# A change to a kernel

A Trainium2 kernel in raw Bass. Each change is traced through the code before it is run; then its result is given, and at the end why.

## The inputs

From the reference program:

~~~python
D_MODEL = 1024
BATCH = 1
SEQ = 512
DEPTH = 1
ATT_HEADS = 8
ATT_HEAD_DIM = 64
ATT_WIDTH = ATT_HEADS * ATT_HEAD_DIM
ROPE_FRACTION_DIV = 4
ATT_ROPE_DIM = ATT_HEAD_DIM // ROPE_FRACTION_DIV
ROPE_THETA = 500000.0
IDX_HEADS = 4
IDX_DIM = 64
IDX_ROPE_DIM = IDX_DIM // ROPE_FRACTION_DIV
TOPK_MAX = 256
Q_BLOCK = 128
RET_HEADS = 4
RET_QK_DIM = 64
RET_V_DIM = 128
RET_QK_WIDTH = RET_HEADS * RET_QK_DIM
RET_V_WIDTH = RET_HEADS * RET_V_DIM
RET_CHUNK = 128
RET_THETA = 10000.0
MIX_WIDTH = ATT_WIDTH + RET_V_WIDTH
SPLITS = (ATT_WIDTH, ATT_WIDTH, ATT_WIDTH, ATT_WIDTH,
          IDX_HEADS * IDX_DIM, IDX_DIM, IDX_HEADS,
          RET_QK_WIDTH, RET_QK_WIDTH, RET_V_WIDTH, RET_V_WIDTH)
IN_WIDTH = 4 * ATT_WIDTH + IDX_HEADS * IDX_DIM + IDX_DIM + IDX_HEADS + 2 * RET_QK_WIDTH + 2 * RET_V_WIDTH
EPS = 1e-6
kernel_name = "hymba_dsa_retention_gated_layer"
_drawn_inputs = setup_inputs
def setup_inputs(seed: int = 0) -> dict:
    key = jax.random.key(seed)
    kx, kg, kin, kout, kf = jax.random.split(key, 5)
    x = jax.random.normal(kx, (BATCH, SEQ, D_MODEL), jnp.float32)
    norm_gain = 1.0 + 0.02 * jax.random.normal(kg, (DEPTH, D_MODEL), jnp.float32)
    w_in = jax.random.normal(kin, (DEPTH, D_MODEL, IN_WIDTH), jnp.float32) * (D_MODEL ** -0.5)
    w_out = jax.random.normal(kout, (DEPTH, MIX_WIDTH, D_MODEL), jnp.float32) * (MIX_WIDTH ** -0.5)
    final_gain = 1.0 + 0.02 * jax.random.normal(kf, (D_MODEL,), jnp.float32)
    return {"x": x, "norm_gain": norm_gain, "w_in": w_in, "w_out": w_out, "final_gain": final_gain}
def setup_inputs(seed=0):
    import zlib
    import numpy as np
    out = dict(_drawn_inputs(seed))
    spreads = {}
    factors = {'norm_gain': 2.987, 'final_gain': 2.874}
    for name, (base, spread) in spreads.items():
        noise = np.random.default_rng([zlib.crc32(name.encode()), seed]).standard_normal(out[name].shape)
        drawn = base * np.exp(spread * noise) if base else spread * noise
        out[name] = __import__('jax').numpy.asarray(drawn.astype(out[name].dtype))
    for name, factor in factors.items():
        out[name] = (out[name] * factor).astype(out[name].dtype)
    return out
~~~

## The kernel

This version passes the check below. Parts that the changes do not touch are left out, as marked.

~~~python
from contextlib import ExitStack
import numpy as np
import concourse.bass as bass
from concourse import mybir
F32 = mybir.dt.float32
F32R = mybir.dt.float32r
ALU = mybir.AluOpType
ACT = mybir.ActivationFunctionType
P = 128
SEQ, D_MODEL = 512, 1024
MT = SEQ // P
KT = D_MODEL // P
HEADS, HD = 8, 64
ATT_W = HEADS * HD
IDX_HEADS, IDX_DIM = 4, 64
ROPE_HALF = HD // 4 // 2
ROPE_THETA = 500000.0
TOPK = min(256, SEQ // 4)
RH, RQK, RV = 4, 64, 128
RET_THETA = 10000.0
RET_HALF = RQK // 2
# ... lines 22 to 24 left out
NEVER = -2e38
IDX_W = IDX_HEADS * IDX_DIM + IDX_DIM + IDX_HEADS
BASE = 4 * ATT_W
# ... lines 28 to 35 stand in the diff
KH = KT // 2
KQ = 2
QS = KT // KQ
UNITS = QS * (NCH + OUT_CH)
RAW, RING = 3, 6
GROUPS = NCH * MT
OUT_PIECES = [(m, n * CW, CW) for n in range(OUT_CH) for m in range(MT)]
# ... lines 43 to 53 stand in the diff
TAB_WIDTHS = [("att_cos", MT * ROPE_HALF), ("att_sin", MT * 2 * ROPE_HALF),
              ("ret_cos", MT * RET_HALF), ("ret_sin", MT * 2 * RET_HALF), ("decay", RH * P),
              ("xi", 2 * P), ("zeta", RH), ("g_chunk", 2), ("causal", P)]
TAB, TAB_W = {}, 0
# ... lines 58 to 62 left out
NORM = KT
FIRST_ROW = SEQ + IDX_W
def tables():
    t = np.zeros((P, TAB_W), np.float32)
    def put(name, a):
        lo, hi = TAB[name]
# ... lines 69 to 99 left out
        src = w_in[0]
    else:
        c0, w, src = CW * (c - NCH), CW, w_out[0]
# ... lines 103 to 108 left out
def steps_before_mix(m):
    return min(STEPS, GROUPS - 2 + m - ATT0)
# ... lines 111 to 115 left out
def rounds_at(slot):
    done = 0
    for g in range(TOPK0, slot + 1):
        n = min(4 if g <= 9 else 3 if g <= 17 else 2, ROUNDS * (MT - 1) - done)
        done += n
    return range(done - n, done) if slot >= TOPK0 else range(0)
# ... lines 122 to 126 left out
def hymba_layer(nc, x, w_in, w_out, final_gain, table, first, out):
    with ExitStack() as ctx:
        def sb(name, shape, dt=F32):
            return ctx.enter_context(nc.sbuf_tensor(name, shape, dt))
# ... lines 131 to 134 left out
        ident = ident_t[:, :]
        xT_hi = sb("xT_hi", [P, KT, SEQ], F32R)
        xT_lo = sb("xT_lo", [P, KT, SEQ], F32R)
# ... lines 138 to 144 left out
        qT = sb("qT", [P, PAIRS, SEQ])
        with nc.sbuf_tensor("idx_z", [P, MT, IDX_ROW], F32) as idx_z:
# ... lines 147 to 153 left out
        v_att = sb("v_att", [P, MT, ATT_W])
        v_ret = sb("v_ret", [P, MT, RH * RV])
        kz = sb("kz", [P, MT, RH * RQK])
        zt = sb("zt", [P, 2, CW])
        keys = [None] + [sb(f"keys{b}", [P, (b + 1) * P]) for b in range(1, MT)]
        top8 = sb("top8", [P, 8])
        work = sb("work", [P, 4, SEQ])
# ... lines 161 to 166 stand in the diff
                   for k in range(KT) for lo in [(NORM if k < KH else 0) + (k % KH) * FIRST_ROW]]
        xT_raw = [t[:, 0:SEQ] for t in first_k]
        x_rows = [v_ret[:, 0:2, :], v_ret[:, 2:4, :], v_att[:, 0:2, :], v_att[:, 2:4, :]]
        x_rows = [t.rearrange("p a c -> p (a c)") for t in x_rows]
        th = sb("th", [P, CW])
        tmp = sb("tmp", [P, CW])
        rope_a, rope_b = th, tmp
# ... lines 174 to 179 stand in the diff
        ssq, rstd, half_rstd = small[:, 8:12], small[:, 12:16], small[:, 16:20]
# ... lines 181 to 187 stand in the diff
        x_again = retT[:, 0:4, :]
        fgain = retT[:, 4:6, :].rearrange("p a c -> p (a c)")
        bank = [ctx.enter_context(nc.psum_tensor(f"bank{i}", [P, 512], F32)) for i in range(8)]
        proj_ps, score_ps, trans_ps, att_ps, mid_ps = bank[0:2], bank[2:4], bank[4:6], bank[6], bank[7]
        idx_ps = bank[2:6]
        def sems(names):
            return [sem(n) for n in names.split()]
        tab_early_in, tab_in, fgain_in, left_stored, right_stored = sems(
            "tab_early_in tab_in fgain_in left_stored right_stored")
        first0_in, first1_in = sems("first0_in first1_in")
# ... lines 198 to 201 left out
        warm_up_zero, ident_zero, ident_done, warmed, minus_half_done = sems(
            "warm_up_zero ident_zero ident_done warmed minus_half_done")
        xhi_done, xlo_done, whi_first, wlo_first = sems("xhi_done xlo_done whi_first wlo_first")
        sq_even, sq_odd, rstd_done, hrstd_done = sems("sq_even sq_odd rstd_done hrstd_done")
        whi_done, wlo_done, w_used, proj_done, z_done, z_scaled = sems(
            "whi_done wlo_done w_used proj_done z_done z_scaled")
        rope_step, rope_done, t_done, t_evac, qx_done = sems("rope_step rope_done t_done t_evac qx_done")
        idx_lo_done, idx_mm, relu_done, score_step, round_step, mask_done = sems(
# ... lines 210 to 218 stand in the diff
        mixT_mm, mixhi_done, mixlo_done = sems("mixT_mm mixhi_done mixlo_done")
        h_part, h_added, h_gained, h_sq, h_step, left_ready, right_ready = sems(
            "h_part h_added h_gained h_sq h_step left_ready right_ready")
        def T(name):
            lo, hi = TAB[name]
# ... lines 224 to 230 left out
        def raw_unit(u):
            w = unit_source(u, w_in, w_out)[1]
            if u < QS:
                lo = (NORM if KQ * u < KH else 0) + KQ * u % KH * FIRST_ROW
# ... lines 235 to 241 left out
        def cols(b):
            return (b + 1) * P
        @block.sync
        def _(sp):
# ... lines 246 to 254 left out
            for u in range(1, QS):
                lo = KQ * u % KH * FIRST_ROW + (NORM if KQ * u < KH else 0)
# ... lines 257 to 286 left out
        def _(pe):
# ... lines 288 to 290 left out
            def first_products(u, kk):
# ... lines 292 to 305 left out
                for m in range(MT):
                    o, t = z_bank(m)[:, 0:IDX_W], slice(m * P, (m + 1) * P)
                    pe.matmul(o, xT_hi[:, k, t], split_unit(w_lo, u)[:, kk, :], start=False, stop=False)
                    mm = pe.matmul(o, xT_lo[:, k, t], split_unit(w_hi, u)[:, kk, :], start=False, stop=False)
                return mm
            def last_products(u, m):
                o, t = z_bank(m)[:, 0:IDX_W], slice(m * P, (m + 1) * P)
                for kk in range(KQ):
# ... lines 314 to 316 left out
                    mm = pe.matmul(o, xT_lo[:, k, t], split_unit(w_hi, u)[:, kk, :], start=False, stop=k == KT - 1)
                mm.then_inc(proj_done, 1)
            def proj(g, q):
                if g < GROUPS:
                    c, m, c0, w = g // MT, g % MT, 0, CHUNKS[g // MT][2]
                else:
                    m, c0, w = OUT_PIECES[g - GROUPS]
                    c, c0 = NCH + c0 // CW, c0 % CW
                u = QS * c + q
# ... lines 326 to 337 stand in the diff
                        pe.wait_ge(mixlo_done, 2 * (m + 1))
                pe.wait_ge(wlo_done, u + 1)
                o = proj_ps[g % 2][:, 0:w]
                hi = w_hi[:, u % RING, :].rearrange("p (k c) -> p k c", k=KQ)
                lo = w_lo[:, u % RING, :].rearrange("p (k c) -> p k c", k=KQ)
                for kk in range(KQ):
# ... lines 344 to 349 stand in the diff
                if q == QS - 1:
                    mm.then_inc(proj_done, 1)
                elif m == MT - 1:
                    mm.then_inc(w_used, 1)
            def transpose_group(g):
                i = transposed(g)
                if i is None:
                    return
# ... lines 358 to 363 stand in the diff
                    mm = pe.transpose(mid_ps[:, j * P:(j + 1) * P], zt[:, g % 2, j * P:(j + 1) * P], ident)
                mm.then_inc(t_done, 1)
            def transpose_index(m):
# ... lines 367 to 369 left out
                for j in range(3):
                    mm = pe.transpose(idx_t_ps(m)[:, j * P:(j + 1) * P], idx_z[:, m, j * P:(j + 1) * P], ident)
                mm.then_inc(t_done, 1)
            def index_logits(b):
                if b == 1:
                    pe.wait_ge(idx_lo_done, MT)
                for h in range(IDX_HEADS):
                    n = IDX_HEADS * (b - 1) + h
                    if n >= IDX_HEADS:
                        pe.wait_ge(relu_done, n - IDX_HEADS + 1)
                    else:
                        pe.wait_ge(z_done, MT)
# ... lines 382 to 407 stand in the diff
            def scores(s):
                b, p = s // PAIRS, s % PAIRS
                pe.wait_ge(klo_done, MT)
                pe.wait_ge(q_lo_done, b + 1)
                pe.wait_ge(q_rest_done, b + 1)
                for hh in range(2):
# ... lines 414 to 419 left out
                    pe.matmul(o, q_lh[:, h, :], k_stack[:, h, 0:cols(b)], start=False, stop=True).then_inc(qk_done, 1)
            def ret_scores(n):
                pe.wait_ge(t_evac, 4 * MT)
                pe.wait_ge(q_padded, 2 * (n + 1))
                if n >= 1:
                    pe.wait_ge(y_ret_psum, n)
                for p in range(2):
                    mm = pe.matmul(mid_ps[:, 2 * p * P:2 * (p + 1) * P], krT[:, p, n * P:(n + 1) * P],
                                   q_pad[:, p, :, :], start=True, stop=True)
                mm.then_inc(st_mm, 1)
            def ret_kv(n):
                pe.wait_ge(st_evac, n + 1)
                for h in range(RH):
                    r = 64 * (h % 2)
                    mm = pe.matmul(mid_ps[r:r + 64, (h // 2) * RV:(h // 2 + 1) * RV],
                                   kz[:, n, h * RQK:(h + 1) * RQK], v_ret[:, n, h * RV:(h + 1) * RV],
                                   start=True, stop=True)
                mm.then_inc(kv_mm, 1)
            def ret_out(n):
                pe.wait_ge(st_evac, n + 1)
                pe.wait_ge(state_step, RH * min(n + 1, MT - 1))
                for p in range(2):
                    if n:
                        pe.matmul(mid_ps[:, 2 * p * RV:2 * (p + 1) * RV], qxT[:, p, n * P:(n + 1) * P],
                                  state[:, (n - 1) % 2, p, :], start=True, stop=False)
                    for h in (2 * p, 2 * p + 1):
                        mm = pe.matmul(mid_ps[:, h * RV:(h + 1) * RV], st_sb[:, h * P:(h + 1) * P],
# ... lines 447 to 462 stand in the diff
            pe.wait_ge(xlo_done, KT)
            pe.wait_ge(wlo_done, QS)
            for m in range(MT):
                last_products(QS - 1, m)
            for g in range(MT, GROUPS + OUT_GROUPS):
# ... lines 468 to 472 left out
                if g >= RET0 + 1 and (g - RET0) % 2 == 1 and (g - RET0) // 2 < MT - 1:
                    ret_kv((g - RET0) // 2)
                if 0 <= g - (GROUPS - 1) < MT:
# ... lines 476 to 481 stand in the diff
                proj(g, 3)
                if g == MT + 1:
                    transpose_index(2)
                    transpose_index(3)
                retention = RET0 <= g < RET0 + 2 * MT
# ... lines 487 to 500 left out
        def _(act):
# ... lines 502 to 526 left out
            act.activation(split_unit(w_hi, 0)[:, 1, :], raw_unit(0)[:, 1, :], ACT.Copy).then_inc(whi_done, 1)
# ... lines 528 to 532 left out
            def project_out(g):
                c, m = g // MT, g % MT
                act.wait_ge(proj_done, g + 1)
                if c == 0:
                    k0, k1 = 4 * IDX_DIM, 5 * IDX_DIM
                    act.activation(idx_z[:, m, 0:k1], z_bank(g)[:, 0:k1], ACT.Copy)
                    act.activation(idx_z[:, m, k1:IDX_ROW], z_bank(g)[:, k0:IDX_W], ACT.Copy).then_inc(z_done, 1)
                    return
                if c == 1 and m % 2 == 0:
                    act.wait_ge(hrstd_done, m // 2 + 1)
                src = z_bank(g)
                scale = rstd[:, m:m + 1]
                i = transposed(g)
                if i is not None:
                    if i >= MT + 2:
                        act.wait_ge(t_done, i - 1)
                    act.activation(zt[:, g % 2, :], src[:, :], ACT.Copy, scale=scale).then_inc(z_done, 1)
                elif c in (C_V, C_RV):
# ... lines 551 to 564 stand in the diff
                    return
                c, m = g // MT, g % MT
                t = slice(m * P, (m + 1) * P)
                act.wait_ge(t_done, i + 1)
                if c == 0:
# ... lines 570 to 573 left out
                    act.activation(idx_kh[:, t], ps[:, 2 * P:3 * P], ACT.Copy).then_inc(t_evac, 1)
                    return
                if c == 2:
# ... lines 577 to 579 left out
                    ins.then_inc(t_evac, 1)
# ... lines 581 to 583 left out
                src = mid_ps[:, :].rearrange("p (a t) -> p a t", a=4)
                dst = {1: qT, C_RQK: retT[:, 0:4, :]}[c][:, :, t]
                act.activation(dst, src, ACT.Copy).then_inc(t_evac, 1)
            def relus(b):
                for h in range(IDX_HEADS):
# ... lines 589 to 592 left out
                    act.activation(work[:, h, 0:cols(b)], idx_ps[h][:, 0:cols(b)], ACT.Relu).then_inc(relu_done, 1)
            def round_q(b, dst, r, hh):
                return act.activation(dst[r:r + 64, hh::2, :], qT[64 * hh:64 * hh + 64, :, b * P:(b + 1) * P], ACT.Copy)
            def block_q_hi(b):
                if b:
                    act.wait_ge(qk_done, HEADS * b)
# ... lines 599 to 602 left out
                round_q(b, q_lh, 64, 0).then_inc(q_rest_done, 1)
            def exps(s):
# ... lines 605 to 615 stand in the diff
                    act.wait_ge(pt_done, 2 * s + hh + 1)
                    if s >= 1:
                        act.wait_ge(pv_done, s)
                    elif hh == 0:
                        act.wait_ge(score_step, 5 * (MT - 1))
                    act.activation(probT[:, hh, 0:cols(b)], trans_ps[hh][:, 0:cols(b)], ACT.Copy).then_inc(pt_evac, 1)
            def ret_squares(n):
                act.wait_ge(ret_mm, n + 1)
                if n == 0:
                    act.wait_ge(warmed, 1)
                for h in range(RH):
                    if h == 0 and n:
                        act.wait_ge(ret_step, 3 * n)
                        act.wait_ge(ret_sq, RH * n)
# ... lines 630 to 640 stand in the diff
            square_x(0)
            project_out(1)
# ... lines 643 to 647 left out
            for g in range(MT, GROUPS + OUT_GROUPS):
                for u in splits_at(g):
                    split_hi(u)
                if 0 <= g - (GROUPS - 1) < MT:
                    mix_hi(g - (GROUPS - 1))
                if g == MT + 1:
                    transposed_out(0)
                    transposed_out(1)
                if g >= MT + 2:
# ... lines 657 to 662 stand in the diff
                    transposed_out(2)
                    transposed_out(3)
                if 0 <= g - ATT0 - 1 < STEPS:
                    probT_out(g - ATT0 - 1)
                next_block = block_split_at(g)
                if next_block is not None:
                    block_q_hi(next_block)
                if 0 <= g - ATT0 < STEPS:
# ... lines 671 to 676 stand in the diff
                    i = g - GROUPS
                    act.wait_ge(h_added, i + 1)
                    if i:
                        act.wait_ge(h_sq, i)
                    else:
                        act.wait_ge(ret_sq, RH * MT)
# ... lines 683 to 685 left out
                    act.activation(junk[:, 0:w], x_again[:, tile % 4, c0:c0 + w], ACT.Square,
                                   scale=D_MODEL ** -0.5, accum_out=out_ms[:, i:i + 1]).then_inc(h_sq, 1)
                    if complete:
# ... lines 689 to 691 left out
                        act.activation(right, right, ACT.Copy, scale=out_rstd[:, m:m + 1]).then_inc(right_ready, 1)
# ... lines 693 to 695 left out
        def _(pool):
            step = 0
            def xi_times_q(m):
                t = slice(m * P, (m + 1) * P)
                pool.wait_ge(t_evac, 3 * MT + m + 1)
# ... lines 701 to 730 left out
            for pair in range(2):
# ... lines 732 to 741 left out
                for s in range(2):
# ... lines 743 to 746 left out
                    last = chain(pool.tensor_tensor(tb[:, :, :, here], z[:, :, :, there], sin[:, :, :, here], ALU.mult))
                pool.wait_ge(rope_step, last)
                pool.tensor_tensor(z[:, :, :, 0:2 * ROPE_HALF], ta, tb, ALU.add).then_inc(rope_done, 2)
            for g in range(MT, GROUPS):
# ... lines 751 to 754 left out
                ret = c == C_RQK
                heads = 8
                half = RET_HALF if ret else ROPE_HALF
                z4 = zt[:, g % 2, 0:heads * HD].rearrange("p (h d) -> p h d", h=heads)
                z = z4[:, :, 0:2 * half].rearrange("p h (s e) -> p h s e", s=2)
                ta = rope_a[:, 0:heads * 2 * half].rearrange("p (h s e) -> p h s e", h=heads, s=2)
                tb = rope_b[:, 0:heads * 2 * half].rearrange("p (h s e) -> p h s e", h=heads, s=2)
                cos = T("ret_cos" if ret else "att_cos")[:, m * half:(m + 1) * half]
                sin = T("ret_sin" if ret else "att_sin")[:, 2 * m * half:2 * (m + 1) * half]
                cos = cos.rearrange("p (h e) -> p h e", h=1).broadcast_to([P, heads, half])
# ... lines 765 to 770 stand in the diff
                for s in range(2):
                    chain(pool.tensor_tensor(ta[:, :, s, :], z[:, :, s, :], cos, ALU.mult))
                    last = chain(pool.tensor_tensor(tb[:, :, s, :], z[:, :, 1 - s, :],
                                                    sin[:, :, s, :].broadcast_to([P, heads, half]), ALU.mult))
                pool.wait_ge(rope_step, last)
                add = pool.tensor_tensor(z, ta, tb, ALU.add)
                if c in (1, 2):
                    add.then_inc(rope_done, 1)
                    continue
                last = chain(add)
                pool.wait_ge(rope_step, last)
                pool.tensor_tensor(kz[:, m, :].rearrange("p (h d) -> p h d", h=RH), z4[:, RH:2 * RH, :],
                                   T("zeta").rearrange("p (h d) -> p h d", d=1).broadcast_to([P, RH, RQK]),
                                   ALU.mult).then_inc(rope_done, 1)
# ... lines 785 to 821 left out
        def _(dve):
# ... lines 823 to 888 left out
            def index_scores(b):
                dve.wait_ge(z_scaled, b + 1)
                for h in range(IDX_HEADS):
                    dve.wait_ge(relu_done, IDX_HEADS * (b - 1) + h + 1)
                    src, w = work[:, h, 0:cols(b)], w_idx[:, b, h:h + 1]
# ... lines 894 to 904 left out
            def topk_round(r):
                b = 1 + r // ROUNDS
                dve.wait_ge(round_step, 2 * r) if r else None
                dve.wait_ge(score_step, 5 * b)
                dve.max(top8[:, :], keys[b][:, :]).then_inc(round_step, 1)
                dve.wait_ge(round_step, 2 * r + 1)
                dve.match_replace(keys[b][:, :], top8[:, :], keys[b][:, :], TAKEN).then_inc(round_step, 1)
                if r % ROUNDS == ROUNDS - 1:
                    dve.wait_ge(round_step, 2 * r + 2)
                    dve.tensor_scalar(keys[b][:, :], keys[b][:, :], NEVER, MASKED, ALU.is_gt, ALU.mult).then_inc(mask_done, 1)
            def masked_max(s):
                b = s // PAIRS
                dve.wait_ge(mask_done, b) if b else None
                if s:
                    dve.wait_ge(negmax_done, s)
                    dve.wait_ge(exp_done, 2 * s)
                for hh in range(2):
                    dve.wait_ge(qk_done, 2 * s + hh + 1)
                    if s:
                        dve.wait_ge(pt_done, 2 * s + hh - 1)
                    if b == 0:
                        mask, o = T("causal"), prob[:, hh, 0:P]
                    else:
                        mask, o = keys[b][:, :], prob[:, hh, 0:cols(b)]
                    dve.tensor_tensor_reduce(out=o, in0=score_ps[hh][:, 0:cols(b)], in1=mask, scale=1.0, scalar=TAKEN,
                                             op0=ALU.add, op1=ALU.max, accum_out=row_max[:, hh:hh + 1]).then_inc(max_done, 1)
# ... lines 931 to 973 stand in the diff
                    dve.wait_ge(ret_mm, n)
                dve.tensor_tensor(st_sb[:, :], mid_ps[:, :], T("decay"), ALU.mult).then_inc(st_evac, 1)
            def next_state(n):
                dve.wait_ge(kv_mm, n + 1)
                if n:
                    dve.wait_ge(state_step, RH * n)
# ... lines 980 to 983 left out
                for h in range(RH):
# ... lines 985 to 989 left out
                    else:
                        ins = dve.scalar_tensor_tensor(out=state[r, n % 2, p, w], in0=state[r, (n - 1) % 2, p, w],
                                                       scalar=T("g_chunk")[r, p:p + 1], in1=kv,
                                                       op0=ALU.mult, op1=ALU.add)
# ... lines 994 to 1016 stand in the diff
                h = x_again[:, tile % 4, c0:c0 + width]
                dve.wait_ge(proj_done, GROUPS + i + 1)
                dve.wait_ge(again_in[tile % 4], 16 * (tile // 4 + 1))
                dve.tensor_tensor(h, proj_ps[i % 2][:, 0:width], h, ALU.add).then_inc(h_added, 1)
                dve.wait_ge(h_added, i + 1)
                dve.wait_ge(fgain_in, 16)
                if i == 0:
                    dve.wait_ge(qk_done, 2 * STEPS)
                dve.tensor_tensor(h_out[:, m, w], h, fgain[:, w], ALU.mult).then_inc(h_gained, 1)
            def normalise(m, i):
# ... lines 1027 to 1029 left out
                dve.tensor_scalar(h_out[:, m, w], h_out[:, m, w], out_rstd[:, m:m + 1], None, ALU.mult).then_inc(left_ready, 1)
            for g in range(MT, GROUPS + OUT_GROUPS):
# ... lines 1032 to 1036 left out
                if 0 <= g - 2 - 2 * MT < MT:
                    key_lo(g - 2 - 2 * MT)
                if g >= RET0 + 1 and (g - RET0) % 2 == 1 and (g - RET0) // 2 < MT - 1:
# ... lines 1040 to 1047 stand in the diff
                    if c0 + w == D_MODEL:
# ... lines 1049 to 1066 stand in the diff
def kernel(**inputs):
    import concourse.bacc as bacc
    from concourse.bass_utils import run_bass_kernel_spmd
# ... lines 1070 to 1079 left out
~~~

## The check

Each version is built for the chip and then run in the instruction-level simulator with its race detector on. The run must end, and the outputs must be finite and agree with the reference within bounds. A version can fail by a data race, a semaphore race, a deadlock, NaN or inf, wrong values, a read of memory that it has not written, or a refusal by the build. The simulator fills memory that was never written with NaN and refuses most reads of bytes that still belong to an earlier tile. The race detector takes semaphore waits and drains, with what follows from them, as order. Queue order serves between TensorE's matmuls and transposes, except in the row-tile case below; on another engine it does not order a compute instruction's write after an earlier compute instruction's read, whatever the distance. It also counts as data races, when nothing orders them, two engines on one PSUM bank and 32-partition quadrant, reads included; two matmuls from different row tiles of one tiling mode into one bank and quadrant; and two Pool instructions in which different Q7 cores both read or both write the same 16 partitions, the cores being counted from each operand's start partition. A wait on an engine's compute instruction covers its earlier compute instructions. Most reads of SBUF or PSUM bytes last written under another tensor's name are refused, padding included.

## Change 1, to the kernel above

~~~diff
--- before.py
+++ after.py
@@ -28,8 +28,8 @@
 CHUNKS = [("idx", BASE, IDX_W), ("q", 0, ATT_W), ("k", ATT_W, ATT_W), ("v", 2 * ATT_W, ATT_W),
           ("ret_qk", BASE + IDX_W, 2 * RH * RQK),
           ("ret_v", BASE + IDX_W + 2 * RH * RQK, RH * RV),
-          ("ret_gate", BASE + IDX_W + 2 * RH * RQK + RH * RV, RH * RV),
-          ("att_gate", 3 * ATT_W, ATT_W)]
+          ("att_gate", 3 * ATT_W, ATT_W),
+          ("ret_gate", BASE + IDX_W + 2 * RH * RQK + RH * RV, RH * RV)]
 NCH = len(CHUNKS)
 CW = 512
 OUT_CH = D_MODEL // CW
@@ -43,11 +43,12 @@
 OUT_PIECES[-1:] = [(MT - 1, D_MODEL - CW + w, CW // 2) for w in (0, CW // 2)]
 OUT_GROUPS = len(OUT_PIECES)
 LEFT = 5 * P
-C_V, C_RQK, C_RV, C_RG, C_AG = 3, 4, 5, 6, 7
+C_V, C_RQK, C_RV, C_AG, C_RG = 3, 4, 5, 6, 7
 ATT0 = MT * C_RQK
 PAIRS = HEADS // 2
 STEPS = MT * PAIRS
-RET0 = MT * C_RG
+RET0 = MT * C_AG
+STASHED = 2
 TOPK0 = 6
 ROUNDS = TOPK // 8
 WARM_UP = 9
@@ -161,6 +162,7 @@
         prob = work[:, 0:2, :]
         probT = work[:, 2:4, :]
         mix = sb("mix", [P, MT, 2 * ATT_W])
+        attT = mix[:, :, 0:ATT_W]
         first_in = [t[:, :, :].rearrange("p m c -> p (m c)") for t in (mix, x_h)]
         gain = first_in[0][:, 0:NORM]
         first_k = [first_in[k // KH][:, lo:lo + FIRST_ROW]
@@ -174,6 +176,7 @@
         junk = sb("junk", [P, CW])
         st_sb = sb("st_sb", [P, RH * P])
         q_pad = sb("q_pad", [P, 2, 2, P])
+        half_rstd_row = sb("half_rstd_row", [P, SEQ])
         state = zt[:, :, :].rearrange("p n (a e) -> p n a e", a=2)
         small = sb("small", [P, 128])
         squares = [half.rearrange("p a c -> p (a c)") for half in (work[:, 0:2, :], work[:, 2:4, :])]
@@ -181,7 +184,7 @@
         row_max = small[:, 20:22]
         neg_max = small[:, 22:24]
         den = small[:, 24:40].rearrange("p (b h) -> p b h", b=2)
-        rden, acoef = small[:, 40:48], small[:, 48:56]
+        rden = small[:, 40:44].rearrange("p (s h) -> p s h", s=2)
         ret_ms, ret_r, rcoef = small[:, 56:60], small[:, 60:64], small[:, 64:68]
         out_ms, out_ms1, out_rstd = small[:, 92:92 + OUT_GROUPS], small[:, 76:80], small[:, 80:84]
         minus_half, ms_eps = small[:, 84:88], small[:, 88:92]
@@ -210,9 +213,11 @@
             "idx_lo_done idx_mm relu_done score_step round_step mask_done")
         klo_done, q_hi_done, q_rest_done, q_lo_done, qk_done, max_done, negmax_done, exp_done = sems(
             "klo_done q_hi_done q_rest_done q_lo_done qk_done max_done negmax_done exp_done")
-        pt_done, pt_evac, pv_done, att_step, y_att_psum, att_mixed = sems(
-            "pt_done pt_evac pv_done att_step y_att_psum att_mixed")
-        tanh_done, rgate_done, agate_psum = sems("tanh_done rgate_done agate_psum")
+        rden_done, p_scaled = sems("rden_done p_scaled")
+        pt_done, pt_evac, pv_done, y_stashed, att_mixed = sems(
+            "pt_done pt_evac pv_done y_stashed att_mixed")
+        tanh_done, rgate_done, az_done, agate_done = sems("tanh_done rgate_done az_done agate_done")
+        rstd_spread, rstd_turned, rstd_row_done = sems("rstd_spread rstd_turned rstd_row_done")
         q_pad_zeroed, q_padded = sems("q_pad_zeroed q_padded")
         state_zeroed, st_mm, st_evac, kv_mm, state_step = sems("state_zeroed st_mm st_evac kv_mm state_step")
         ret_mm, ret_sq, ret_step, y_ret_psum, ret_mixed = sems("ret_mm ret_sq ret_step y_ret_psum ret_mixed")
@@ -326,12 +331,12 @@
                 if q == 0:
                     if MT <= g < MT + 2:
                         pe.wait_ge(z_done, g - MT + 1)
-                    elif MT + 2 <= g < MT * C_RG + 2:
+                    elif MT + 2 <= g < MT * C_AG + 2:
                         pe.wait_ge(z_done, g - 1)
-                    elif MT * C_RG + 2 <= g < MT * C_AG + 2:
+                    elif MT * C_AG + 2 <= g < MT * C_RG + 2:
+                        pe.wait_ge(az_done, g - 2 - MT * C_AG + 1)
+                    elif MT * C_RG + 2 <= g < GROUPS + 2:
                         pe.wait_ge(rgate_done, g - 2 - MT * C_RG + 1)
-                    elif MT * C_AG + 2 <= g < GROUPS + 2:
-                        pe.wait_ge(agate_psum, g - 2 - MT * C_AG + 1)
                     elif g >= GROUPS + 2:
                         pe.wait_ge(h_added, g - 2 - GROUPS + 1)
                     if g >= GROUPS:
@@ -344,6 +349,12 @@
                     k = KQ * q + kk
                     xh, xl = (t[:, k, m * P:(m + 1) * P] for t in (xT_hi, xT_lo))
                     first, last = k == 0, k == KT - 1
+                    if c == C_AG:
+                        e = slice(m * P, (m + 1) * P)
+                        pe.matmul(o, hi[:, kk, e], xT_hi[:, k, :], start=first, stop=False)
+                        pe.matmul(o, lo[:, kk, e], xT_hi[:, k, :], start=False, stop=False)
+                        mm = pe.matmul(o, hi[:, kk, e], xT_lo[:, k, :], start=False, stop=last)
+                        continue
                     pe.matmul(o, xh, hi[:, kk, c0:c0 + w], start=first, stop=False)
                     pe.matmul(o, xh, lo[:, kk, c0:c0 + w], start=False, stop=False)
                     mm = pe.matmul(o, xl, hi[:, kk, c0:c0 + w], start=False, stop=last)
@@ -358,6 +369,8 @@
                 pe.wait_ge(rope_done, i + 1)
                 if i > MT:
                     pe.wait_ge(t_evac, i)
+                if i == 3 * MT:
+                    pe.wait_ge(rstd_row_done, 1)
                 if 2 * MT < i <= 3 * MT:
                     pe.wait_ge(klo_done, i - 2 * MT)
                 for j in range(4):
@@ -382,26 +395,35 @@
                     q, o = idx_q[:, h, b * P:(b + 1) * P], idx_ps[h][:, 0:cols(b)]
                     pe.matmul(o, q, idx_kh[:, 0:cols(b)], start=True, stop=False)
                     pe.matmul(o, q, idx_kl[:, 0:cols(b)], start=False, stop=True).then_inc(idx_mm, 1)
+            def turn_rstd():
+                pe.wait_ge(rstd_spread, 1)
+                pe.wait_ge(t_evac, 3 * MT)
+                pe.wait_ge(klo_done, MT)
+                for m in range(MT):
+                    mm = pe.transpose(mid_ps[:, m * P:(m + 1) * P], junk[:, m * P:(m + 1) * P], ident)
+                mm.then_inc(rstd_turned, 1)
             def values(s):
                 b, p = s // PAIRS, s % PAIRS
-                if p == 0 and b >= 1:
-                    pe.wait_ge(y_att_psum, b)
-                for hh in range(2):
-                    h = 2 * p + hh
-                    pe.wait_ge(pt_evac, 2 * s + hh + 1)
-                    for j in range(b + 1):
-                        mm = pe.matmul(att_ps[:, h * HD:(h + 1) * HD], probT[:, hh, j * P:(j + 1) * P],
-                                       v_att[:, j, h * HD:(h + 1) * HD], start=(j == 0), stop=(j == b))
+                if p == 0 and 1 <= b <= STASHED:
+                    pe.wait_ge(y_stashed, b)
+                elif p == 0 and b > STASHED:
+                    pe.wait_ge(att_mixed, b)
+                pe.wait_ge(pt_evac, 2 * s + 2)
+                for j in range(b + 1):
+                    for hh in range(2):
+                        h = 2 * p + hh
+                        mm = pe.matmul(att_ps[64 * hh:64 * hh + 64, p * P:(p + 1) * P], v_att[:, j, h * HD:(h + 1) * HD],
+                                       probT[:, hh, j * P:(j + 1) * P], start=(j == 0), stop=(j == b))
                 mm.then_inc(pv_done, 1)
             def transpose_probs(s):
                 b = s // PAIRS
                 for hh in range(2):
-                    pe.wait_ge(exp_done, 2 * s + hh + 1)
+                    pe.wait_ge(p_scaled, 2 * s + hh + 1)
                     if s >= 1:
                         pe.wait_ge(pt_evac, 2 * s + hh - 1)
                     for m in range(MT):
-                        if s == steps_before_mix(m):
-                            pe.wait_ge(mixlo_done, 2 * m + hh + 1)
+                        if hh and s == steps_before_mix(m):
+                            pe.wait_ge(mixlo_done, 2 * m + 2)
                     for j in range(b + 1):
                         mm = pe.transpose(trans_ps[hh][:, j * P:(j + 1) * P], prob[:, hh, j * P:(j + 1) * P], ident)
                     mm.then_inc(pt_done, 1)
@@ -447,16 +469,14 @@
                                        v_ret[:, n, h * RV:(h + 1) * RV], start=(n == 0), stop=(n == 0 or h % 2 == 1))
                 mm.then_inc(ret_mm, 1)
             def transpose_mix(m):
-                pe.wait_ge(att_mixed, m + 1)
                 pe.wait_ge(ret_mixed, m + 1)
                 pe.wait_ge(pt_evac, 2 * steps_before_mix(m))
-                for half in range(2):
-                    if m >= 1:
-                        pe.wait_ge(mixlo_done, 2 * (m - 1) + half + 1)
-                    for j in range(KH):
-                        e = (KH * half + j) * P
-                        mm = pe.transpose(trans_ps[half][:, j * P:(j + 1) * P], mix[:, m, e:e + P], ident)
-                    mm.then_inc(mixT_mm, 1)
+                if m >= 1:
+                    pe.wait_ge(mixlo_done, 2 * m)
+                for j in range(KH):
+                    e = ATT_W + j * P
+                    mm = pe.transpose(trans_ps[1][:, j * P:(j + 1) * P], mix[:, m, e:e + P], ident)
+                mm.then_inc(mixT_mm, 1)
             for u in range(QS - 1):
                 first_products(u, 0)
                 first_products(u, 1).then_inc(w_used, 1)
@@ -476,6 +496,8 @@
                     transpose_mix(g - (GROUPS - 1))
                 if g >= MT + 2:
                     transpose_group(g - 2)
+                if g == ATT0 - 1:
+                    turn_rstd()
                 if MT + 2 <= g <= 2 * MT:
                     index_logits(g - MT - 1)
                 proj(g, 2)
@@ -551,14 +573,18 @@
                     dst = (v_att if c == C_V else v_ret)[:, m, :]
                     act.activation(dst, src[:, :], ACT.Copy, scale=scale).then_inc(z_done, 1)
                 else:
-                    i = g - MT * C_RG
+                    i = g - MT * C_AG
                     if i > MT:
-                        act.wait_ge(agate_psum, i - MT)
+                        act.wait_ge(rgate_done, i - MT)
                     elif i:
-                        act.wait_ge(rgate_done, i)
+                        act.wait_ge(agate_done, i)
                     else:
                         act.wait_ge(rope_done, 4 * MT)
-                    act.activation(th[:, :], src[:, :], ACT.Tanh, scale=half_rstd[:, m:m + 1]).then_inc(tanh_done, 1)
+                    if i < MT:
+                        act.wait_ge(az_done, i + 1)
+                        act.activation(th[:, :], attT[:, i, :], ACT.Tanh).then_inc(tanh_done, 1)
+                    else:
+                        act.activation(th[:, :], src[:, :], ACT.Tanh, scale=half_rstd[:, m:m + 1]).then_inc(tanh_done, 1)
             def transposed_out(g):
                 i = transposed(g)
                 if i is None:
@@ -605,11 +631,22 @@
                 b, p = s // PAIRS, s % PAIRS
                 act.wait_ge(negmax_done, s + 1)
                 if p == 0 and b >= 2:
-                    act.wait_ge(y_att_psum, b - 1)
+                    act.wait_ge(rden_done, PAIRS * (b - 1))
                 for hh in range(2):
                     pr = prob[:, hh, 0:cols(b)]
                     act.activation(pr, pr, ACT.Exp, bias=neg_max[:, hh:hh + 1], scale=HD ** -0.5,
                                    accum_out=den[:, b % 2, 2 * p + hh:2 * p + hh + 1]).then_inc(exp_done, 1)
+            def scale_probs(s):
+                b = s // PAIRS
+                act.wait_ge(rden_done, s + 1)
+                for hh in range(2):
+                    pr = prob[:, hh, 0:cols(b)]
+                    act.activation(pr, pr, ACT.Copy, scale=rden[:, s % 2, hh:hh + 1]).then_inc(p_scaled, 1)
+            def stash_y(b):
+                act.wait_ge(pv_done, PAIRS * (b + 1))
+                act.wait_ge(q_lo_done, b + 1)
+                act.activation(qT[:, :, b * P:(b + 1) * P], att_ps[:, :].rearrange("p (a t) -> p a t", a=PAIRS),
+                               ACT.Copy).then_inc(y_stashed, 1)
             def probT_out(s):
                 b = s // PAIRS
                 for hh in range(2):
@@ -630,11 +667,16 @@
                     act.activation(junk[:, h * RV:(h + 1) * RV], mid_ps[:, h * RV:(h + 1) * RV], ACT.Square, scale=RV ** -0.5,
                                    accum_out=ret_ms[:, h:h + 1]).then_inc(ret_sq, 1)
             def mix_hi(m):
+                t = slice(m * P, (m + 1) * P)
                 act.wait_ge(proj_done, GROUPS - MT + m + 1)
-                for half in range(2):
-                    act.wait_ge(mixT_mm, 2 * m + half + 1)
-                    act.activation(xT_hi[:, KH * half:KH * (half + 1), m * P:(m + 1) * P],
-                                   trans_ps[half][:, :].rearrange("p (k t) -> p k t", k=KH), ACT.Copy).then_inc(mixhi_done, 1)
+                act.wait_ge(att_mixed, m + 1)
+                act.activation(xT_hi[:, 0:KH, t], attT[:, :, t], ACT.Copy).then_inc(mixhi_done, 1)
+                act.wait_ge(mixT_mm, m + 1)
+                act.activation(xT_hi[:, KH:KT, t], trans_ps[1][:, :].rearrange("p (k t) -> p k t", k=KH),
+                               ACT.Copy).then_inc(mixhi_done, 1)
+            def rstd_row():
+                act.wait_ge(rstd_turned, 1)
+                act.activation(half_rstd_row[:, :], mid_ps[:, :], ACT.Copy).then_inc(rstd_row_done, 1)
             split_hi(QS)
             split_hi(QS + 1)
             project_out(0)
@@ -657,6 +699,8 @@
                     transposed_out(g - 2)
                 if MT + 2 <= g <= 2 * MT:
                     relus(g - MT - 1)
+                if g == ATT0 - 1:
+                    rstd_row()
                 if g < GROUPS:
                     project_out(g)
                 if g == MT + 1:
@@ -671,6 +715,11 @@
                     exps(g - ATT0)
                 if next_block is not None:
                     block_q_rest(next_block)
+                if 0 <= g - ATT0 < STEPS:
+                    scale_probs(g - ATT0)
+                done = g - ATT0 - 2
+                if 0 <= done < PAIRS * STASHED and done % PAIRS == PAIRS - 1:
+                    stash_y(done // PAIRS)
                 if RET0 <= g < RET0 + 2 * MT and (g - RET0) % 2 == 1:
                     ret_squares((g - RET0) // 2)
                 if g >= GROUPS:
@@ -765,6 +814,11 @@
                 sin = sin.rearrange("p (h s e) -> p h s e", h=1, s=2)
                 if ret:
                     pool.wait_ge(tab_in, 16)
+                if i == 3 * MT:
+                    pool.wait_ge(warmed, 1)
+                    pool.wait_ge(hrstd_done, 2)
+                    pool.tensor_copy(junk[:, :].rearrange("p (m t) -> p m t", m=MT), half_rstd.rearrange(
+                        "p (m t) -> p m t", t=1).broadcast_to([P, MT, P])).then_inc(rstd_spread, 1)
                 zg = g + 1
                 pool.wait_ge(z_done, zg)
                 pool.wait_ge(rope_done, i)
@@ -931,43 +985,46 @@
                 dve.wait_ge(max_done, 2 * s + 2)
                 dve.tensor_scalar(neg_max, row_max, -(HD ** -0.5), None, ALU.mult).then_inc(negmax_done, 1)
             tmp_last_read = [None]
-            def gate(g):
-                i = g - MT * C_RG
-                m, ret = i % MT, i < MT
-                dve.wait_ge(tanh_done, i + 1)
-                w = slice(ATT_W, 2 * ATT_W) if ret else slice(0, ATT_W)
-                straight = ret or m == MT - 1
+            def att_z(n):
+                g = MT * C_AG + n
+                dve.wait_ge(proj_done, g + 1)
+                dve.wait_ge(rstd_row_done, 1)
+                dve.tensor_tensor(attT[:, n, :], proj_ps[g % 2][:, :], half_rstd_row[:, :], ALU.mult).then_inc(az_done, 1)
+            def att_gate(n):
+                dve.wait_ge(tanh_done, n + 1)
+                dve.scalar_tensor_tensor(out=attT[:, n, :], in0=th[:, :], scalar=1.0, in1=attT[:, n, :], op0=ALU.add,
+                                         op1=ALU.mult).then_inc(agate_done, 1)
+            def ret_gate(m):
+                dve.wait_ge(tanh_done, MT + m + 1)
+                straight = m == MT - 1
+                half = mix[:, m, ATT_W:2 * ATT_W]
                 if not straight and tmp_last_read[0]:
                     dve.wait_ge(*tmp_last_read[0])
-                dst = mix[:, m, w] if straight else tmp[:, :]
-                dve.scalar_tensor_tensor(out=dst, in0=th[:, :], scalar=1.0, in1=proj_ps[g % 2][:, :], op0=ALU.add,
-                                         op1=ALU.mult).then_inc(rgate_done if ret else agate_psum, 1)
+                dve.scalar_tensor_tensor(out=half if straight else tmp[:, :], in0=th[:, :], scalar=1.0,
+                                         in1=proj_ps[(MT * C_RG + m) % 2][:, :], op0=ALU.add,
+                                         op1=ALU.mult).then_inc(rgate_done, 1)
                 if not straight:
-                    dve.wait_ge(agate_psum, m + 1)
-                    dve.wait_ge(y_att_psum, m + 1)
-                    dve.tensor_tensor(mix[:, m, w], mix[:, m, w], tmp[:, :], ALU.mult).then_inc(att_mixed, 1)
-                    tmp_last_read[0] = (att_mixed, m + 1)
+                    dve.wait_ge(rgate_done, m + 1)
+                    dve.wait_ge(y_ret_psum, m + 1)
+                    dve.tensor_tensor(half, half, tmp[:, :], ALU.mult).then_inc(ret_mixed, 1)
+                    tmp_last_read[0] = (ret_mixed, m + 1)
+            def reciprocal(s):
+                b, p = s // PAIRS, s % PAIRS
+                dve.wait_ge(exp_done, 2 * s + 2)
+                if s >= 2:
+                    dve.wait_ge(p_scaled, 2 * (s - 1))
+                dve.reciprocal(rden[:, s % 2, :], den[:, b % 2, 2 * p:2 * p + 2]).then_inc(rden_done, 1)
             def attention_out(b):
-                dve.wait_ge(pv_done, PAIRS * (b + 1))
-                dve.wait_ge(exp_done, 2 * PAIRS * (b + 1))
-                if b:
-                    dve.wait_ge(y_att_psum, b)
-                dve.reciprocal(rden, den[:, b % 2, :]).then_inc(att_step, 1)
-                dve.wait_ge(att_step, 2 * b + 1)
-                dve.tensor_scalar(acoef, rden, half_rstd[:, b:b + 1], None, ALU.mult).then_inc(att_step, 1)
-                dve.wait_ge(att_step, 2 * b + 2)
-                co = acoef.rearrange("p (h d) -> p h d", d=1).broadcast_to([P, HEADS, HD])
-                src = att_ps[:, :].rearrange("p (h d) -> p h d", h=HEADS)
-                half = mix[:, b, 0:ATT_W]
-                if b < MT - 1:
-                    dve.tensor_tensor(half.rearrange("p (h d) -> p h d", h=HEADS), src, co, ALU.mult).then_inc(y_att_psum, 1)
+                if b == 0:
+                    dve.wait_ge(agate_done, MT)
+                t = slice(b * P, (b + 1) * P)
+                if b < STASHED:
+                    dve.wait_ge(y_stashed, b + 1)
+                    y = qT[:, :, t]
                 else:
-                    dve.wait_ge(*tmp_last_read[0])
-                    dve.tensor_tensor(tmp[:, :].rearrange("p (h d) -> p h d", h=HEADS), src, co, ALU.mult).then_inc(y_att_psum, 1)
-                    dve.wait_ge(y_att_psum, b + 1)
-                    dve.wait_ge(agate_psum, MT)
-                    dve.tensor_tensor(half, half, tmp[:, :], ALU.mult).then_inc(att_mixed, 1)
-                    tmp_last_read[0] = (att_mixed, MT)
+                    dve.wait_ge(pv_done, PAIRS * (b + 1))
+                    y = att_ps[:, :].rearrange("p (a t) -> p a t", a=PAIRS)
+                dve.tensor_tensor(attT[:, :, t], y, attT[:, :, t], ALU.mult).then_inc(att_mixed, 1)
             def decayed(n):
                 dve.wait_ge(st_mm, n + 1)
                 if n:
@@ -994,23 +1051,22 @@
                     ins.then_inc(state_step, 1)
             def retention_out(n):
                 dve.wait_ge(ret_step, 3 * n + 3)
-                if tmp_last_read[0]:
-                    dve.wait_ge(*tmp_last_read[0])
-                dve.tensor_tensor(tmp[:, :].rearrange("p (h d) -> p h d", h=RH),
-                                  mid_ps[:, :].rearrange("p (h d) -> p h d", h=RH),
-                                  rcoef.rearrange("p (h d) -> p h d", d=1).broadcast_to([P, RH, RV]),
-                                  ALU.mult).then_inc(y_ret_psum, 1)
+                half, y = mix[:, n, ATT_W:2 * ATT_W], mid_ps[:, :].rearrange("p (h d) -> p h d", h=RH)
+                co = rcoef.rearrange("p (h d) -> p h d", d=1).broadcast_to([P, RH, RV])
+                if n < MT - 1:
+                    dve.tensor_tensor(half.rearrange("p (h d) -> p h d", h=RH), y, co, ALU.mult).then_inc(y_ret_psum, 1)
+                    return
+                dve.wait_ge(*tmp_last_read[0])
+                dve.tensor_tensor(tmp[:, :].rearrange("p (h d) -> p h d", h=RH), y, co, ALU.mult).then_inc(y_ret_psum, 1)
                 dve.wait_ge(y_ret_psum, n + 1)
                 dve.wait_ge(rgate_done, n + 1)
-                half = mix[:, n, ATT_W:2 * ATT_W]
                 dve.tensor_tensor(half, half, tmp[:, :], ALU.mult).then_inc(ret_mixed, 1)
-                tmp_last_read[0] = (ret_mixed, n + 1)
             def mix_lo(m):
-                for half in range(2):
+                t = slice(m * P, (m + 1) * P)
+                for half, mixed in enumerate((attT[:, :, t], trans_ps[1][:, :].rearrange("p (k t) -> p k t", k=KH))):
                     dve.wait_ge(mixhi_done, 2 * m + half + 1)
-                    ks, t = slice(KH * half, KH * (half + 1)), slice(m * P, (m + 1) * P)
-                    dve.tensor_tensor(xT_lo[:, ks, t], trans_ps[half][:, :].rearrange("p (k t) -> p k t", k=KH),
-                                      xT_hi[:, ks, t].bitcast(F32), ALU.subtract).then_inc(mixlo_done, 1)
+                    ks = slice(KH * half, KH * (half + 1))
+                    dve.tensor_tensor(xT_lo[:, ks, t], mixed, xT_hi[:, ks, t].bitcast(F32), ALU.subtract).then_inc(mixlo_done, 1)
             def add_residual(i):
                 m, c0, width = OUT_PIECES[i]
                 w, tile, c0 = slice(c0, c0 + width), c0 // CW * MT + m, c0 % CW
@@ -1040,8 +1096,10 @@
                     next_state((g - RET0) // 2)
                 if 0 <= g - (GROUPS - 1) < MT:
                     mix_lo(g - (GROUPS - 1))
+                if MT * C_AG <= g < MT * C_RG:
+                    att_z(g - MT * C_AG)
                 if MT * C_RG <= g < GROUPS:
-                    gate(g)
+                    ret_gate(g - MT * C_RG)
                 if g >= GROUPS:
                     add_residual(g - GROUPS)
                     m, c0, w = OUT_PIECES[g - GROUPS]
@@ -1049,18 +1107,26 @@
                         normalise(m, g - GROUPS)
                 if MT + 2 <= g <= 2 * MT:
                     index_scores(g - MT - 1)
+                if MT * C_RG <= g < MT * C_RG + STASHED:
+                    attention_out(g - MT * C_RG)
                 s = g - ATT0 - 2
-                if 0 <= s < STEPS and s % PAIRS == PAIRS - 1:
+                if PAIRS * STASHED <= s < STEPS and s % PAIRS == PAIRS - 1:
                     attention_out(s // PAIRS)
                 if RET0 <= g < RET0 + 2 * MT and (g - RET0) % 2 == 0:
                     decayed((g - RET0) // 2)
                 if 0 <= g - ATT0 < STEPS:
                     masked_max(g - ATT0)
+                if MT * C_AG <= g < MT * C_RG:
+                    att_gate(g - MT * C_AG)
                 if block_split_at(g) is not None:
                     block_q_lo(block_split_at(g))
                 if RET0 <= g < RET0 + 2 * MT and (g - RET0) % 2 == 1:
                     retention_out((g - RET0) // 2)
-                for r in rounds_at(g):
+                for r in rounds_at(g)[:1]:
+                    topk_round(r)
+                if 0 <= g - ATT0 < STEPS:
+                    reciprocal(g - ATT0)
+                for r in rounds_at(g)[1:]:
                     topk_round(r)
     return nc
 _INS = ["x", "w_in", "w_out", "final_gain"]
~~~

### Trace

1. The diff, in order.
- CHUNKS, C_*: att_gate becomes chunk 6 (groups 24-27) and ret_gate chunk 7 (28-31). RET0 = MT * C_AG = 24, as before. STASHED = 2.
- SBUF: attT is a view of mix[:, :, 0:512]; half_rstd_row is new, 2 KiB per partition; rden is small[:, 40:44] as [P,2,2]; acoef goes.
- Semaphores: rden_done, p_scaled, y_stashed, az_done, agate_done and three rstd_* come; att_step, y_att_psum and agate_psum go.
- PE: bank-reuse waits in proj, swapped operands for C_AG, turn_rstd into mid_ps, transposed values into att_ps, p_scaled in transpose_probs, and transpose_mix for the retention half only, in trans_ps[1].
- ACT: tanh source, scale_probs, stash_y into qT, mix_hi, rstd_row.
- Pool: a spread of half_rstd into junk.
- DVE: att_z, att_gate, ret_gate, reciprocal, attention_out, retention_out, mix_lo and a new loop order.

2. Reuse of proj_ps. z_done ends at 24. Group 25 waits z_done 24; group 26 waits az_done 1, group 29 az_done 4; group 30 waits rgate_done 1, group 33 rgate_done 4; group 34 waits h_added 1. Does ACT still read the bank of group 24? No: the tanh reads `attT[:, i, :]`, so att_z is the only reader and az_done is enough. For groups 28-31 the tanh reads the bank, but ret_gate waits tanh_done first, so rgate_done covers both.

3. Attention gate values. For C_AG the stationary operand is `hi[:, kk, e]`, 128 features, and the moving one `xT_hi[:, k, :]`, 512 tokens; the output is one bank of [feature, token]. The three products are hi·xhi, lo·xhi and hi·xlo, as before. att_z makes z/2 and att_gate (1 + tanh(z/2))·z/2. The row: junk[p, mP+i] = half_rstd[p, m], so after the transpose mid_ps[i, mP+p] = half_rstd[p, m], the value of token mP+p. Right.

4. Does swapping the chunks matter for xT? Groups 24-27 read all 512 tokens. mix_hi(0) overwrites block 0 after proj_done 29, when they are finished, and groups 28-31 read only their own block. Closed by `act.wait_ge(proj_done, GROUPS - MT + m + 1)`.

5. The row at g = 15. PE waits rstd_spread 1, t_evac 12 and klo_done 4. Pool gives the spread at the head of ret_qk group 16 (i = 12), before its z_done wait, so it needs nothing from group 16. The last k evacuation is at ACT g = 13, and key_lo(3) at DVE g = 13. The next transpose into mid_ps, i = 12, waits rstd_row_done. No cycle shows here.

6. values. Output `att_ps[64 * hh:64 * hh + 64, p * P:(p + 1) * P]`: the j loop interleaves two open accumulation groups in one bank. Can one start clear the other's bits? The Trainium skill's page on PSUM says the zero region is bank × the quadrants written. hh 0 writes quadrants 0-1, hh 1 quadrants 2-3, so no. A later p clears bits of finished groups only, not data. All 128 rows contract, so no differing row tiles arise. Feature p·128 + 64hh + d is head 2p + hh, which matches attT.

7. att_ps reuse and the stash. values(4) waits y_stashed 1, values(8) y_stashed 2, values(12) att_mixed 3. stash_y(b) overwrites a qT block whose readers are the q splits; it waits q_lo_done b+1 and pv_done, and scores waited q_rest_done b+1. Ordered.

8. rden and den. reciprocal(s) writes slot s%2 after p_scaled 2(s-1), so scale_probs(s-2) has finished. exps(8) reuses den half 0 after rden_done 4. transpose_probs waits p_scaled 2s+hh+1, and masked_max(s) writes prob only after pt_done. Ordered.

9. New cross-engine pair: `act.wait_ge(rden_done, s + 1)` in scale_probs and `dve.wait_ge(exp_done, 2 * s + 2)` in reciprocal, both in the same loop trip g = 16 + s.
- g = 16: DVE runs masked_max(0), perhaps a round, then reciprocal(0); ACT runs exps(0), then scale_probs(0). Fine.
- g = 24: DVE runs att_z(0), decayed(0), masked_max(8), att_gate(0), then reciprocal(8). ACT runs project_out(24) with tanh 0 after az_done 1, then exps(8), scale_probs(8). att_gate(0) needs tanh_done 1, which precedes. Fine.

10. g = 25, s = 9, n = 0. ACT order: project_out(25), probT_out(8), exps(9), scale_probs(9), stash_y(1) (done = 7), then ret_squares(0). DVE order: att_z(1), masked_max(9), att_gate(1), then `retention_out((g - RET0) // 2)` = retention_out(0), then one top-k round, then reciprocal(9).
Is there a loop? scale_probs(9) waits rden_done 10, which only reciprocal(9) gives. reciprocal(9) stands behind retention_out(0) in the DVE queue, and that begins `dve.wait_ge(ret_step, 3 * n + 3)`, ret_step 3. ret_squares(0), which fills ret_ms and raises ret_sq, stands behind scale_probs(9) on ACT.

11. Does ret_step 3 need ret_squares(0)? The instructions that raise ret_step are in lines left out. The printed lines around them: ret_squares(n) for n ≥ 1 waits ret_step 3n before it rewrites ret_ms, so the three steps of trip n - 1 start from ret_ms; retention_out multiplies by rcoef, the coefficient made from those mean squares. The third step of n = 0 therefore uses the accumulator outputs of ret_squares(0), and a correct version must wait for ret_sq 4. Could the steps run sooner? No: their data does not exist until ACT passes scale_probs(9).
The cycle: scale_probs(9) → reciprocal(9) → retention_out(0) → ret_step 3 → ret_sq 4 → ret_squares(0) → scale_probs(9). Each queue is taken in program order (the Trainium skill's TensorE page calls ACT and DVE strict FIFO), so no timing avoids it. The earlier version had no ACT wait on DVE between exps and ret_squares; scale_probs is the added link.

12. The rest. tmp: ret_gate(0) writes it after tanh_done 5, behind rope_done 16; ret_gate(1) waits ret_mixed 1; retention_out(3) waits ret_mixed 3. mix_hi(3) at ACT g = 34 needs att_mixed 4, given at DVE g = 33 after values(15). trans_ps[1]: transpose_mix(0) waits pt_evac 28, and transpose_probs(14) with hh = 1 waits mixlo_done 2. These hold.

13. Weighing. Buffers, banks and arithmetic followed above close. The cycle at g = 25 is met on every schedule, before any output is stored; its only unseen link is the wait on ret_sq, which the data flow demands. The forecast is a hang, with ACT held at scale_probs(9) and DVE at retention_out(0).

Verdict before the run: it deadlocks (chance of passing: 4 in 100).

### Result

The version deadlocked.

~~~text
DeadlockException: Deadlock detected!
simulate(): machine quiescent with 11 timeline(s) still parked — deadlock:
  Core 0: DVE waits for PL, PL waits for ACT, ACT waits for DVE.
  Core 0: DVE is stuck at I-3421 (TensorTensor, kernel.py:1057): ret_step (Sem182) is 0 and must be >= 3. PL I-2781 (TensorScalarPtr, kernel.py:760) would add 1, but PL is stuck at it; 11 more instructions would add to it.
  Core 0: PL is stuck at I-2781 (TensorScalarPtr, kernel.py:760): ret_sq (Sem181) is 0 and must be >= 4. ACT I-2381 (Activation, kernel.py:667) would add 1, but comes 5 instructions after I-2374, where ACT is stuck; 15 more instructions would add to it.
  Core 0: ACT is stuck at I-2374 (Activation, kernel.py:644): rden_done (Sem159) is 9 and must be >= 10. DVE I-3424 (Reciprocal, kernel.py:1016) would add 1, but comes 2 instructions after I-3421, where DVE is stuck; 6 more instructions would add to it.
  Core 0: SP is stuck at I-119 (DMACopy, kernel.py:254): wlo_done (Sem135) is 30 and must be >= 31. DVE I-3448 (TensorTensor, ker
~~~

## Trying a fix

Steps 10 and 11 found this cycle. DVE's retention_out(0) awaits ret_step 3, Pool awaits ret_sq 4, and ACT's scale_probs(9) awaits rden_done 10, two DVE instructions later. Issuing reciprocal(9) first breaks it without moving ret_squares relative to unseen PE waits. The SP line is cut.

~~~diff
--- before.py
+++ after.py
@@ -1121,10 +1121,10 @@
                 if block_split_at(g) is not None:
                     block_q_lo(block_split_at(g))
-                if RET0 <= g < RET0 + 2 * MT and (g - RET0) % 2 == 1:
-                    retention_out((g - RET0) // 2)
                 for r in rounds_at(g)[:1]:
                     topk_round(r)
                 if 0 <= g - ATT0 < STEPS:
                     reciprocal(g - ATT0)
+                if RET0 <= g < RET0 + 2 * MT and (g - RET0) % 2 == 1:
+                    retention_out((g - RET0) // 2)
                 for r in rounds_at(g)[1:]:
                     topk_round(r)
~~~

reciprocal(9) needs only exp_done 20 and p_scaled 16, both raised before ACT reaches scale_probs(9), so ret_squares(0) can follow. The same order serves trips 27, 29 and 31, and no top-k round is left there. No count or space changes. The risk is a later fault the hang hid: a race around qT, whose stash may meet another tensor's view in left-out lines, or a PE wait in the left-out tail of the loop. Passing is likely. Chance of passing: 80 in 100.

The patched version passed the check.

The run confirms that the reordered DVE queue breaks the ring, though not on a chip. No wait is added or dropped, and the reciprocal no longer stands behind `retention_out(0)`, so the patch cures the fault. It does not hold `retention_out(n)` behind any further ACT work, since the `ret_squares(n)` that it needs already stands behind that trip's `exps` and `scale_probs` on ACT. The try leaned on left-out PE lines only to prefer this place. Moving `ret_squares` ahead of `scale_probs` on ACT is another place, and no run tested it.

## Why change 1 failed

A wait can be met only if neither its giver nor anything queued ahead of the giver depends, through any engine, on work queued behind the wait. This follows from in-order queues. Before the change, the printed lines show no ACT wait on DVE from the end of `exps` to `ret_squares` (the body of `block_q_rest` is left out), and the reciprocals stood in `attention_out`, which no ACT instruction ahead of `ret_squares` in that trip awaited.

A chip would hang too: the semaphore waits are the program's own, and the Trainium skill's page on debugging hangs lists an unsatisfiable set of semaphore waits as a cause. Not run on a chip.

The trace in hindsight. The forecast of a hang was right, by the real cause, and steps 10 and 11 decided it. One detail of step 10 is false: DVE runs no top-k round at g = 25, since `rounds_at` gives 4 rounds a trip for g = 6 to 9, 3 for g = 10 to 17 and 2 for g = 18 to 21, which makes all 48. The cycle does not depend on that round. Step 11 rested on left-out lines for who raises ret_step and that it waits for ret_sq; the message settles both, naming Pool as the middle engine. Step 12 closed mix_hi(3) and the tmp reads; the patched version keeps those lines and passes, which agrees. The SP wait on wlo_done names a DVE instruction as its giver, so it is likely a consequence of the stopped DVE.

To carry over. When a change adds a wait on one engine for a result of another inside a shared loop trip, write out each engine's order for a trip where every optional block is active, and check that neither the giver nor anything queued ahead of it depends, even through a third engine, on work queued behind the new wait.
